# A change to a kernel

A Trainium2 kernel in Tile. Each change is traced through the code before it is run; then its result is given, and at the end why.

## The inputs

From the reference program:

~~~python
D_MODEL = 1024
BATCH = 1
SEQ = 2048
DEPTH = 1
D_INNER = D_MODEL
M_WIDTH = D_INNER // 2
M_HEADS = 4
M_HEAD_DIM = M_WIDTH // M_HEADS
H_WIDTH = D_INNER - M_WIDTH
H_GROUPS = 8
HYENA_ORDER = 2
N_DIR = 2
CHUNK = 128
FILTER_EMB = 33
FILTER_HIDDEN = 64
N_SIN = 3
DECAY_TARGET = 1e-2
FAST_DECAY_PCT = 0.3
SLOW_DECAY_PCT = 1.5
D_FF = 4 * D_MODEL
N_GATE = 2 * N_DIR * M_HEADS
EPS = 1e-6
OFF_MQ = 0
OFF_MK = OFF_MQ + M_WIDTH
OFF_HV = OFF_MK + M_WIDTH
OFF_HX1 = OFF_HV + H_WIDTH
OFF_HX2 = OFF_HX1 + H_WIDTH
N_CONV = OFF_HX2 + H_WIDTH
OFF_MV = N_CONV
OFF_MO = OFF_MV + M_WIDTH
OFF_GATE = OFF_MO + M_WIDTH
N_IN = OFF_GATE + N_GATE
kernel_name = "hybrid_mlstm_hyena_sandwich_block"
_drawn_inputs = setup_inputs
def setup_inputs(seed: int = 0) -> dict:
    key = jax.random.key(seed)
    ks = jax.random.split(key, 32)
    f32 = jnp.float32
    nrm = lambda k, shape, scale: jax.random.normal(k, shape, f32) * scale
    gain = lambda k, n: 1.0 + 0.05 * jax.random.normal(k, (n,), f32)
    i_bias = nrm(ks[6], (M_HEADS,), 0.1)
    f_bias = jnp.linspace(3.0, 6.0, M_HEADS, dtype=f32) + nrm(ks[7], (M_HEADS,), 0.1)
    i_bias_b = nrm(ks[8], (M_HEADS,), 0.1)
    f_bias_b = jnp.linspace(3.0, 6.0, M_HEADS, dtype=f32) + nrm(ks[9], (M_HEADS,), 0.1)
    return {
        "x": jax.random.normal(ks[0], (BATCH, SEQ, D_MODEL), f32),
        "norm_mix_pre": gain(ks[1], D_MODEL),
        "norm_mix_post": gain(ks[2], D_MODEL),
        "norm_mlp_pre": gain(ks[3], D_MODEL),
        "norm_mlp_post": gain(ks[4], D_MODEL),
        "w_in": nrm(ks[5], (D_MODEL, N_IN), D_MODEL ** -0.5),
        "b_gates": jnp.concatenate([i_bias, f_bias, i_bias_b, f_bias_b]),
        "conv_w": nrm(ks[10], (3, N_CONV), 3 ** -0.5),
        "conv_b": nrm(ks[11], (N_CONV,), 0.02),
        "mlstm_norm_w": gain(ks[12], M_WIDTH),
        "hyena_norm_w": gain(ks[13], H_WIDTH),
        "filt_w1": nrm(ks[14], (FILTER_EMB, FILTER_HIDDEN), FILTER_EMB ** -0.5),
        "filt_b1": nrm(ks[15], (FILTER_HIDDEN,), 0.02),
        "filt_w2": nrm(ks[16], (FILTER_HIDDEN, FILTER_HIDDEN), FILTER_HIDDEN ** -0.5),
        "filt_b2": nrm(ks[17], (FILTER_HIDDEN,), 0.02),
        "filt_w3": nrm(ks[18], (FILTER_HIDDEN, FILTER_HIDDEN), FILTER_HIDDEN ** -0.5),
        "filt_b3": nrm(ks[19], (FILTER_HIDDEN,), 0.02),
        "filt_w4": nrm(ks[20], (FILTER_HIDDEN, N_DIR * HYENA_ORDER * H_WIDTH), FILTER_HIDDEN ** -0.5),
        "filt_freq": 1.0 + 0.05 * jax.random.normal(ks[21], (N_SIN, FILTER_HIDDEN), f32),
        "filt_bias": nrm(ks[22], (HYENA_ORDER, H_WIDTH), 0.1),
        "w_out": nrm(ks[23], (D_INNER, D_MODEL), D_INNER ** -0.5),
        "w_mlp_in": nrm(ks[24], (D_MODEL, D_FF), D_MODEL ** -0.5),
        "w_mlp_out": nrm(ks[25], (D_FF, D_MODEL), D_FF ** -0.5),
    }
def setup_inputs(seed=0):
    import zlib
    import numpy as np
    out = dict(_drawn_inputs(seed))
    spreads = {}
    factors = {'filt_bias': 3.608}
    for name, (base, spread) in spreads.items():
        noise = np.random.default_rng([zlib.crc32(name.encode()), seed]).standard_normal(out[name].shape)
        drawn = base * np.exp(spread * noise) if base else spread * noise
        out[name] = __import__('jax').numpy.asarray(drawn.astype(out[name].dtype))
    for name, factor in factors.items():
        out[name] = (out[name] * factor).astype(out[name].dtype)
    return out
~~~

## The kernel

This version passes the check below. Parts that the changes do not touch are left out, as marked.

~~~python
import math
from contextlib import ExitStack
import numpy as np
import concourse.bass as bass
from concourse import mybir
F32 = mybir.dt.float32
F32R = mybir.dt.float32r
AF = mybir.ActivationFunctionType
ALU = mybir.AluOpType
AX = mybir.AxisListType
PSUM = bass.MemoryType.PSUM
DRAM = bass.MemoryType.DRAM
S = 2048
D = 1024
# ... lines 15 to 33 left out
    tp = 2.0 * np.pi
# ... lines 35 to 44 left out
    s1i = np.zeros((128, 2, 128))
# ... lines 46 to 53 left out
        s1i[q, 0, q] = wre.T / 4096
        s1i[q, 1, q] = wim.T / 4096
# ... lines 56 to 105 left out
    pos = np.arange(S, dtype=f32)[:, None]
# ... lines 107 to 117 left out
    pa, pb = p % 64, p // 64
    out["c_t"] = np.ascontiguousarray(-np.stack([tn[64 * pa + 2 * g + pb] for g in range(32)], axis=1))
    return out
class Builder:
    def __init__(self, nc, tc, io, out):
        self.nc, self.tc, self.io, self.out = nc, tc, io, out
        self.pe, self.dve, self.act, self.pool = nc.tensor, nc.vector, nc.scalar, nc.gpsimd
    def mm3(self, ps, w, x, first, last):
        pe = self.pe
        if not isinstance(x, tuple):
            pe.matmul(ps, w, x, start=first, stop=last)
            return
        pe.matmul(ps, w[1], x[0], start=first, stop=False)
        pe.matmul(ps, w[0], x[1], start=False, stop=False)
        pe.matmul(ps, w[0], x[0], start=False, stop=last)
    def split(self, hi, lo, src, eng_lo=None, eng_hi=None):
        eng_hi = eng_hi or self.act
        if eng_hi is self.act:
            self.act.copy(hi, src)
        else:
            eng_hi.tensor_copy(hi, src)
        (eng_lo or self.dve).tensor_tensor(lo, src, hi.bitcast(F32), ALU.subtract)
    def operand(self, wk, src, name, bufs, eng_lo=None, eng_hi=None, tags=None):
        if name not in SPLIT:
            return src
        tags = tags or ("hi" + name, "lo" + name)
        hi, lo = (wk.tile(list(src.shape), F32R, tag=t, name=t, bufs=n) for t, n in zip(tags, bufs))
        self.split(hi, lo, src, eng_lo, eng_hi)
        return hi, lo
    def stage_const(self, wk, name, src, shape, bufs):
        parts = name in SPLIT
        t = wk.tile(shape + [256 if parts else 128], F32R if parts else F32, tag="c" + name, name="c" + name, bufs=bufs)
        if parts:
            self.pool.dma_start(t, src)
        else:
            self.load(t, src)
        return t
    @staticmethod
    def pick(name, c):
        return (c[:, 0:128], c[:, 128:256]) if name in SPLIT else c
    @staticmethod
    def skew(n, lag, early, late, cost=1.0):
# ... lines 160 to 167 left out
    def weave(*parts):
        live = [[g, n, 0.0] for g, n in parts]
        while live:
            p = min(live, key=lambda q: q[2] / q[1])
            try:
                p[2] += next(p[0])
            except StopIteration:
                live.remove(p)
    def load(self, out, in_):
        self.nc.sync.dma_start(out, in_)
    def store(self, out, in_):
        self.nc.scalar.dma_start(out, in_)
    def rstd(self, pool, ss, n, w, tag):
        sd = pool.tile([128, w], F32, tag=tag + "_sd", name=tag + "_sd")
        self.act.activation(sd, ss, AF.Sqrt, scale=1.0 / n, bias=self.eps)
        r = pool.tile([128, w], F32, tag=tag + "_r", name=tag + "_r")
        self.dve.reciprocal(r, sd)
        return r
    def build(self):
        tc, nc = self.tc, self.nc
        with ExitStack() as c:
            cp = c.enter_context(tc.tile_pool(name="cp", bufs=1))
            dr = c.enter_context(tc.tile_pool(name="dr", bufs=1, space=DRAM))
            self.cp = cp
            self.eps = cp.tile([128, 1], F32, name="eps")
            nc.vector.memset(self.eps, EPS)
            self.eye = cp.tile([128, 128], F32, name="eye")
# ... lines 195 to 212 left out
            hp = hs.enter_context(tc.tile_pool(name="hp", bufs=1))
            self.hn = [[hp.tile([128, 8, 512], F32R, name=f"hn{b}{e}") for e in range(2)] for b in range(4)]
            with ExitStack() as c2:
                self.pw = pj.enter_context(tc.tile_pool(name="pwk", bufs=2))
                self.pp = pj.enter_context(tc.tile_pool(name="pps", bufs=4, space=PSUM))
                fk, fw, fp = (c2.enter_context(tc.tile_pool(name="kp", bufs=1, side="right")),
                              c2.enter_context(tc.tile_pool(name="kwk", bufs=2, side="right")),
                              c2.enter_context(tc.tile_pool(name="kps", bufs=2, space=PSUM, side="right")))
                conv = self.convolved(range(8, 20))
                with ExitStack() as c3:
                    self.weave((self.normalise(c3, conv), 45), (self.filter_net(fk, fw, fp), 35))
                fm = (c2.enter_context(tc.tile_pool(name="kmp", bufs=1, side="right")),
# ... lines 225 to 244 stand in the diff
            yield cost
            if i == 29:
                next(values)
        gen = self.gates()
        for i, cost in enumerate(values):
            yield cost
            if i >= 16 and i % 2 == 0:
# ... lines 252 to 260 stand in the diff
        w1 = kp.tile([66, 128], F32, name="w1")
        w23 = kp.tile([128, 2, 128], F32, name="w23")
        pool.memset(w1, 0.0)
        pool.memset(w23, 0.0)
        bf = kp.tile([128, 6], F32, name="bf")
        for i in range(2):
            o = 64 * i
            self.load(w1[33 * i:33 * i + 33, o:o + 64], io["filt_w1"])
# ... lines 269 to 275 left out
        for n in range(3):
            w = w1 if n == 0 else w23[:, n - 1, :]
            for q in range(4):
                cs = slice(q * 512, q * 512 + 512)
                rows = 66 if n == 0 else 128
# ... lines 281 to 284 left out
                yv = wk.tile([128, 512], F32, tag="kt", name="yv", bufs=3)
# ... lines 286 to 293 left out
        io, hid = self.io, self.hid
# ... lines 295 to 334 left out
                kt = wk.tile([128, 512], F32, tag="kt", name="kt", bufs=3)
# ... lines 336 to 355 left out
        io = self.io
        dve, act, pool = self.dve, self.act, self.pool
        wk, ps = pools
# ... lines 359 to 362 left out
            rd = wk.tile([128, 2, 512], F32, tag="rd", name="krd")
# ... lines 364 to 382 left out
    def norm_tile(self, wk, xt, wb, tag, bufs=2):
        ss = wk.tile([128, 1], F32, tag=tag + "ss", name="ss")
        xn = wk.tile([128, D], F32, tag=tag + "xn", name="xn", bufs=bufs)
        self.act.activation(xn, xt, AF.Square, accum_out=ss)
# ... lines 387 to 389 left out
    def transpose_split(self, ps, xn, hi, lo, c0, tag="tp", bufs=2):
        for half in range(2):
            pt = ps.tile([128, 512], F32, tag=tag, name="ptp", bufs=bufs).rearrange("p (q c) -> p q c", q=4)
            for q in range(4):
                k = 4 * half + q
                self.pe.transpose(pt[:, q, :], xn[:, 128 * k:128 * k + 128], self.eye)
            ho = hi[:, 4 * half:4 * half + 4, c0:c0 + 128]
            self.act.copy(ho, pt)
            self.dve.tensor_tensor(lo[:, 4 * half:4 * half + 4, c0:c0 + 128], pt, ho.bitcast(F32), ALU.subtract)
    def normalise(self, c, conv):
        tc, io = self.tc, self.io
        act, dve = self.act, self.dve
        wk = c.enter_context(tc.tile_pool(name="nwk", bufs=2))
        wb = wk.tile([128, D], F32, tag="wb", name="wb", bufs=1)
        xs = {}
        def fetch(t):
            xs[t] = wk.tile([128, D], F32, tag="xt", name="xt", bufs=4)
            self.load(xs[t], io["x"][0, 128 * t:128 * t + 128, :])
# ... lines 408 to 419 left out
                ss = wk.tile([128, 2], F32, tag="ss", name="ss")
                for i in range(2):
                    junk = wk.tile([128, D], F32, tag="junk", name="junk", bufs=1)
# ... lines 423 to 437 left out
        def fetch(q):
            raw = self.pw.tile([128, 520], F32, tag="wf", name="wf")[:, 0:nk * n].rearrange("p (k c) -> p k c", k=nk)
            self.load(raw, wv[:, nk * q:nk * q + nk, c0:c0 + n])
            return raw
        def chunk(raw):
            w = [self.pw.tile([128, 520], F32R, tag=f"w{e}", name=f"w{e}", bufs=4)[:, 0:nk * n]
                 .rearrange("p (k c) -> p k c", k=nk) for e in range(2)]
            self.split(w[0], w[1], raw)
            return w
# ... lines 447 to 454 left out
        io, wk, hn, cw = self.io, self.pw, self.hn, self.cw
# ... lines 456 to 510 left out
    def values_project(self):
        wk, act, dve, N = self.pw, self.act, self.dve, 260
        raws, chunks = {}, {}
        def fetch(g, q):
            raws[g, q] = self.in_weights(2560 + N * g, N)[0](q)
        def chunk(g, q):
            chunks[g, q] = self.in_weights(2560 + N * g, N)[1](raws.pop((g, q)))
        bg = self.cp_bg
        self.load(bg, self.io["b_gates"].partition_broadcast(128))
        fetch(3, 0)
        fetch(3, 1)
        yield 0.0
        self.gtile = wk.tile([128, 512], F32, tag="yc", name="gtile")
        self.gin = self.gtile[:, 0:256].rearrange("p (k c) -> p k c", k=2)
        chunk(3, 0)
        fetch(3, 2)
        chunk(3, 1)
        fetch(3, 3)
        chunk(3, 2)
        chunk(3, 3)
        for g in (3, 2, 1, 0):
            w = [chunks.pop((g, q)) for q in range(4)]
            for t in range(16):
                pt = self.pp.tile([128, 512], F32, tag="pp", name="pt")[:, 0:N]
                for k in range(8):
                    self.mm3(pt, self.hn_tile(t, k), self.row_block(w, k), k == 0, k == 7)
# ... lines 537 to 543 left out
                self.store(self.vo[128 * t:128 * t + 128, N * g:N * g + n], st[:, 0:n])
                if g == 3:
                    for d in range(2):
                        c0 = 8 * d
                        dve.tensor_tensor(self.gin[:, :, 64 * d + (15 - t if d else t):64 * d + 64:16],
                                          pt[:, n + c0:n + c0 + 8].rearrange("p (k h) -> p k h", k=2),
                                          bg[:, c0:c0 + 8].rearrange("p (k h) -> p k h", k=2), ALU.add)
                if g > 0:
                    if t in (4, 10):
                        fetch(g - 1, t // 10)
                    if t == 15:
                        chunk(g - 1, 0)
                        fetch(g - 1, 2)
                        chunk(g - 1, 1)
                        fetch(g - 1, 3)
                        chunk(g - 1, 2)
                        chunk(g - 1, 3)
                yield 2.7
    def gates(self):
        io, dt = self.io, self.dt
        pe, dve, act = self.pe, self.dve, self.act
        st_d = dt([128, 2], "st_d")
# ... lines 566 to 571 left out
        st, ms, sr, mr, gm, dc = self.small
# ... lines 573 to 584 left out
        act.activation(e, e, AF.Exp, scale=-1.0)
# ... lines 586 to 612 left out
        tmp, quant = rc, (r, e, u, l1)
        dve.tensor_scalar(mt, cm, ms[:, 0:1], None, ALU.max)
        act.activation(e, mt, AF.Exp, scale=-1.0, bias=ms[:, 0:1])
        dve.tensor_tensor(tmp, bc, mt, ALU.add)
        act.activation(u, tmp, AF.Exp, scale=-1.0)
        dve.tensor_tensor(gm, bc[:, 127:128], ms[:, 1:2], ALU.subtract)
        act.activation(l1, r, AF.Exp, bias=gm)
        dve.tensor_scalar(l1, l1, KSCALE, None, ALU.mult)
        act.activation(dc, gm, AF.Exp, bias=ms[:, 0:1])
# ... lines 622 to 631 left out
        pt = bank()
# ... lines 633 to 636 left out
        yield
        pt = bank()[:, 0, :]
        pe.matmul(pt[:, 0:64], rev, cm[:, 64:128], start=True, stop=True)
        dve.tensor_copy(cm[:, 64:128], pt[:, 0:64])
        yield
        pt = bank()[:, 0, :]
        pe.transpose(pt, cm, self.eye)
# ... lines 644 to 664 stand in the diff
                self.weights(*divmod(ready, 4))
                ready += 1
            steps = [s for s in (2 * ch - 12, 2 * ch - 11) if h < 3 and 0 <= s < 15]
            if n < 64:
                if steps:
                    self.state_step(h + 1, steps[0])
# ... lines 671 to 691 stand in the diff
        if "v" in which:
            v = m["v"] = wk.tile([128, 16, 129], F32, tag="v", name="v")
            self.load(v[:, :, 0:128], self.vo[:, 128 * h:128 * h + 128].rearrange("(c p) d -> p c d", p=128))
            self.pool.memset(v[:, :, 128:129], 1.0)
        if "q" in which:
# ... lines 697 to 704 stand in the diff
        m["kt", g] = wk.tile([128, 4, 128], F32, tag="ktr", name="ktr", bufs=4)
        self.act.copy(m["kt", g], pt)
    def state_step(self, h, step):
        m, wk, pool = self.mh[h], self.mwk, self.pool
        if step == 0:
            m["st"] = [wk.tile([128, 16, 129], F32, tag=f"st{d}", name=f"st{d}") for d in range(2)]
            pool.memset(m["st"][0][:, 0, :], 0.0)
# ... lines 712 to 718 stand in the diff
        if step == 0:
            weighted(0, 0)
            weighted(1, 3)
# ... lines 722 to 728 stand in the diff
                           start=True, stop=True)
        for d in range(2):
            ch = step if d == 0 else 15 - step
            col = 64 * d + 16 * h + step
            nxt = ch + 1 if d == 0 else ch - 1
            self.dve.scalar_tensor_tensor(sts[d][:, nxt, :], sts[d][:, ch, :], self.decay[:, col:col + 1], pv[:, d, :],
                                          ALU.mult, ALU.add)
    def weights(self, h, g):
        m, wk, pool = self.mh[h], self.mwk, self.pool
        mv = self.mrow.rearrange("(d r) t -> d r t", d=2)
        mb = m["mb", g] = wk.tile([128, 2, 4, 128], F32, tag="mb", name="mb", bufs=3)
# ... lines 740 to 746 stand in the diff
    def scores(self, h, ch):
        m, wk, ps, pe, act = self.mh[h], self.mwk, self.mps, self.pe, self.act
# ... lines 749 to 759 stand in the diff
        for d in range(2):
            col = 64 * d + 16 * h + ch
            act.activation(bs[:, d, :], pb[:, d, :], AF.Copy, scale=self.qt[:, 1, col:col + 1])
        for d in range(2):
            col = 64 * d + 16 * h + ch
            act.activation(mb[:, d, i, :], mb[:, d, i, :], AF.Exp, scale=-1.0, bias=self.qt[:, 0, col:col + 1])
        if i == 3:
            pm = m["pm", g] = wk.tile([128, 2, 4, 128], F32, tag="pm", name="pm")
            self.dve.scalar_tensor_tensor(pm, pS.unsqueeze(1).to_broadcast([128, 2, 4, 128]), KSCALE, mb,
                                          ALU.mult, ALU.mult)
    def values(self, h, ch):
# ... lines 771 to 788 stand in the diff
        ss = m["ss"]
        def denominators():
            ex = self.qt[:, 2, :].rearrange("p (d r) -> p r d", d=2)[:, 16 * h + 4 * g:16 * h + 4 * g + 4, :]
            nd = num[:, :, :, 128]
            dve.scalar_tensor_tensor(den, nd, -1.0, nd, ALU.mult, ALU.max)
            dve.tensor_tensor(den, den, ex, ALU.max)
            dve.reciprocal(den, den)
        def quotients():
            dve.tensor_tensor(nv, nv, den.unsqueeze(3).to_broadcast([128, 4, 2, 128]), ALU.mult)
        def gated():
            pool.tensor_tensor(hs, num[:, :, 0, 0:128], num[:, :, 1, 0:128], ALU.add)
            pool.tensor_tensor(hs, hs, m["o", g], ALU.mult)
        def squares():
            act.activation(sq, hs, AF.Square)
# ... lines 803 to 809 stand in the diff
                                   m["r"][:, c:c + 4].unsqueeze(2).to_broadcast([128, 4, 128]), ALU.mult)
        def stored():
            self.store(self.ym[:, 128 * h:128 * h + 128].rearrange("(c p) d -> p c d", p=128), ht)
# ... lines 813 to 815 left out
        self.later += [(self.now + t, f) for t, f in enumerate(work) if f]
    def hyena(self, pools):
        nc, io, tc, dt = self.nc, self.io, self.tc, self.dt
        pe, dve, act, pool = self.pe, self.dve, self.act, self.pool
        wk, ps = pools
        d1 = [dt([32, 128, 512], f"d1{o}") for o in range(2)]
        d2 = [dt([32, 128, 512], f"d2{o}") for o in range(2)]
        s1 = self.stage_const(wk, "s1", io["c_s1"], [128, 2], 1)
        s1i = self.stage_const(wk, "s1i", io["c_s1i"], [128, 2], 1)
        def bank(name):
            return ps.tile([128, 512], F32, tag="h", name=name)
        def pair(tag, bufs=2):
# ... lines 828 to 837 left out
        def fetch(h):
            ut = wk.tile([128, 512], F32, tag="us", name="ut")
            self.load(ut, self.vp[0][h])
            return self.operand(wk, ut, "s1", (2, 2), eng_lo=pool)
        yield from self.skew(16, 1, fetch, lambda h, u: first(0, h, u), 1.7)
        yield 6.0
        for o in range(2):
# ... lines 845 to 883 left out
            def gate(h):
                rd = pair("rd")
                self.load(rd, d2[o][2 * h:2 * h + 2].rearrange("r p c -> p r c"))
                xg = wk.tile([128, 512], F32, tag="us", name="xg")
                self.load(xg, self.vp[1][h])
                py = bank("py")
                for r in range(2):
                    x = self.operand(wk, rd[:, r, :], "s1i", (2, 2))
                    self.mm3(py, self.pick("s1i", s1i[:, r]), x, r == 0, r == 1)
                zt = wk.tile([128, 512], F32, tag="zz", name="zt", bufs=4)
                dve.tensor_tensor(zt, py, xg, ALU.mult)
                return self.operand(wk, zt, "s1", (2, 2), eng_lo=pool)
            yield from self.skew(16, 2, gate, lambda h, u: first(1, h, u), 3.4)
            yield 6.0
# ... lines 898 to 904 stand in the diff
        r = self.rstd(wk, s1, D, 1, tag)
        for e in range(2):
            cs = slice(512 * e, 512 * e + 512)
            self.dve.scalar_tensor_tensor(tmp[e], src[e], r, wb[:, cs], ALU.mult, ALU.mult)
            self.pool.tensor_tensor(res[:, cs], tmp[e], res[:, cs], ALU.add)
# ... lines 910 to 1003 stand in the diff
            def up(fc, hm, between):
# ... lines 1005 to 1014 stand in the diff
                               for e in range(2)])
                    self.split(w2[f][0], w2[f][1], wf, eng_lo=pool)
                    gh.append(wk.tile([128, 1024], F32R, tag=f"gh{f}", name="gh", bufs=1 + (f == 0)))
# ... lines 1018 to 1024 stand in the diff
                        rl = wk.tile([128, 512], F32, tag="rl", name="rl")
                        act.activation(rl, pt, AF.Relu)
                        dve.tensor_tensor(rl, rl, rl, ALU.mult)
                        self.split(gh[f][:, cs], gl[f][:, cs], rl)
                        between(2 * f + b)
                return gh, gl, w2
            def down(fc, t, g, acc):
                gh, gl, w2 = g
                ts = slice(128 * t, 128 * t + 128)
                for e in range(2):
                    cs = slice(512 * e, 512 * e + 512)
                    po = ps.tile([128, 512], F32, tag="mo", name="mo", bufs=3)
# ... lines 1037 to 1043 left out
            def finish(h, acc):
                xt = wk.tile([128, D], F32, tag="xt", name="xr", bufs=3)
                self.load(xt, self.x1[h])
                parts = (acc[:, 0, :], acc[:, 1, :])
                self.post(wk, parts, wb2, parts, xt, "fo")
                for b, dst in enumerate(self.rows(self.out[0], h)):
                    self.store(dst, xt[32 * b:32 * b + 32, :])
            def rescale(h):
                xt = wk.tile([128, D], F32, tag="xt", name="xt", bufs=3)
# ... lines 1053 to 1057 left out
            for half in range(2):
                acc = None
                for fc in range(n):
                    g = up(fc, hm, lambda i: [finish(t, old[t]) for t in (2 * i, 2 * i + 1)] if fc == 0 and half else None)
                    if fc == 0:
                        acc = [wp.tile([128, 2, 512], F32, tag=f"acc{t}", name=f"acc{t}") for t in range(8)]
                    if fc == n - 1 and half == 0:
                        hm = self.hm_tiles(hp)
                        xn = rescale(8)
# ... lines 1067 to 1073 stand in the diff
                    for t in range(8):
                        down(fc, t, g, acc)
                        if fc == n - 1:
                            finish(8 + t, acc[t])
    def hm_tiles(self, hp):
        return [[hp.tile([128, 8, 512], F32R, tag=f"hm{b}{e}", name=f"hm{b}{e}") for e in range(2)] for b in range(2)]
_INS = ["x", "norm_mix_pre", "norm_mix_post", "norm_mlp_pre", "norm_mlp_post", "w_in", "b_gates", "conv_w", "conv_b",
        "mlstm_norm_w", "hyena_norm_w", "filt_w1", "filt_b1", "filt_w2", "filt_b2", "filt_w3", "filt_b3", "filt_w4",
        "filt_freq", "filt_bias", "w_out", "w_mlp_in", "w_mlp_out"]
def kernel(**inputs):
# ... lines 1084 to 1087 left out
    arrays, io = {}, {}
    host = {n: np.ascontiguousarray(inputs[n]) for n in _INS}
    host.update(host_constants())
    for name, a in host.items():
        full = f"in_{name}_dram"
        arrays[full] = a
        io[name] = nc.dram_tensor(full, a.shape, mybir.dt.from_np(a.dtype), kind="ExternalInput").ap()
# ... lines 1095 to 1099 left out
~~~

## The check

Each version is built for the chip and then run in the instruction-level simulator with its race detector on. The run must end, and the outputs must be finite and agree with the reference within bounds. A version can fail by a data race, a semaphore race, a deadlock, NaN or inf, wrong values, a read of memory that it has not written, or a refusal by the build. The simulator fills memory that was never written with NaN and refuses most reads of bytes that still belong to an earlier tile. Tile gives a tile its slot at its first write; tiles of one tag take their slots in the order in which the code first writes them, while other ready work may be reordered; a deadlock over slots is found when the kernel is built.

## Change 1, to the kernel above

~~~diff
--- before.py
+++ after.py
@@ -225,20 +225,36 @@
                       c2.enter_context(tc.tile_pool(name="kmw", bufs=2, side="right")),
                       c2.enter_context(tc.tile_pool(name="kmps", bufs=1, space=PSUM, side="right")))
                 self.weave((conv, 250), (self.filters(fw, fm, fp), 125))
-            with ExitStack() as c2:
-                hyp = (c2.enter_context(tc.tile_pool(name="hwk", bufs=2, side="right")),
-                       c2.enter_context(tc.tile_pool(name="hps", bufs=3, space=PSUM, side="right")))
-                self.weave((self.project_rest(), 357), (self.long_conv(hyp), 310))
+            hy, early, late, ms = (c.enter_context(ExitStack()) for _ in range(4))
+            hyp = (hy.enter_context(tc.tile_pool(name="hwk", bufs=2, side="right")),
+                   hy.enter_context(tc.tile_pool(name="hps", bufs=3, space=PSUM, side="right")))
+            self.weave((self.project_rest(), 357), (self.long_conv(hyp, hy, early), 330))
             pj.close()
             hs.close()
-            with ExitStack() as c2:
-                for _ in self.mlstm(c2):
-                    pass
-            hp = c.enter_context(tc.tile_pool(name="hmp", bufs=1))
+            self.mtail = late.enter_context(tc.tile_pool(name="mtail", bufs=2, side="right"))
+            self.mwk = ms.enter_context(tc.tile_pool(name="mwk", bufs=2))
+            self.mps = ms.enter_context(tc.tile_pool(name="mps", bufs=5, space=PSUM))
+            rest = self.mlstm()
+            ms.close()
+            self.mpk.close()
+            oc = ExitStack()
+            out = self.out_proj(oc)
+            next(out)
+            rest()
+            late.close()
+            early.close()
+            hp = c.enter_context(tc.tile_pool(name="hmp", bufs=1, side="right"))
+            self.hmp = hp
             self.r1 = hp.tile([128, 16], F32, name="r1")
-            hm = self.hm_tiles(hp)
-            self.out_proj(hm)
-            self.mlp(hp, hm)
+            self.wb1 = hp.tile([128, D], F32, name="wb1")
+            self.load(self.wb1, self.io["norm_mlp_pre"].partition_broadcast(128))
+            self.hm = self.hm_tiles(hp)
+            self.w1p = c.enter_context(tc.tile_pool(name="w1p", bufs=2, side="right"))
+            self.h1p = c.enter_context(tc.tile_pool(name="h1p", bufs=2, space=PSUM, side="right"))
+            for _ in out:
+                pass
+            oc.close()
+            self.mlp()
     def project_rest(self):
         values = self.values_project()
         for i, cost in enumerate(self.convolved(range(8))):
@@ -252,9 +268,19 @@
                 next(gen, None)
         for _ in gen:
             pass
-    def long_conv(self, pools):
+    def long_conv(self, pools, hy, early):
         yield from self.spectra(pools)
         yield from self.hyena(pools)
+        hy.close()
+        self.mearly = early.enter_context(self.tc.tile_pool(name="mearly", bufs=1, side="right"))
+        self.mpk = early.enter_context(ExitStack())
+        self.mps0 = self.mpk.enter_context(self.tc.tile_pool(name="mps0", bufs=1, space=PSUM, side="right"))
+        self.mh = [{} for _ in range(4)]
+        self.head_loads(0, "kvq")
+        yield 4.0
+        for g in (0, 3, 1, 2):
+            self.turned(0, g)
+            yield 1.0
     def filter_net(self, kp, wk, ps):
         io = self.io
         pe, dve, act, pool = self.pe, self.dve, self.act, self.pool
@@ -644,21 +670,14 @@
         dve.tensor_copy(mt, pt)
         self.store(self.mrow, mt)
         yield
-    def mlstm(self, c):
-        wk = self.mwk = c.enter_context(self.tc.tile_pool(name="mwk", bufs=2))
-        self.mps = c.enter_context(self.tc.tile_pool(name="mps", bufs=1, space=PSUM))
-        self.mh = [{} for _ in range(4)]
+    def mlstm(self):
         LAG = 5
-        self.head_loads(0, "kvq")
-        self.head_loads(1, "kq")
-        for g in (0, 1, 2, 3):
-            self.turned(0, g)
+        self.head_loads(1, "kvq")
         for step in range(15):
             self.state_step(0, step)
-            yield 0.6
         ready = 0
         self.later = []
-        for n in range(64 + LAG + 10):
+        for n in range(64 + LAG):
             self.now = n
             h, ch = divmod(n, 16)
             while ready < 16 and ready <= (n + 6) // 4:
@@ -671,21 +690,28 @@
                 self.scores(h, ch)
                 if h < 3 and 2 <= ch < 6:
                     self.turned(h + 1, (0, 3, 1, 2)[ch - 2])
-                if ch == 15 and h < 2:
-                    self.head_loads(h + 2, "kq")
-            if LAG <= n < 64 + LAG:
+            if LAG <= n:
                 self.values(*divmod(n - LAG, 16))
             if len(steps) > 1:
                 self.state_step(h + 1, steps[1])
-            if n % 16 == LAG and h < 3:
-                self.head_loads(h + 1, "v")
-            for t, f in self.later:
-                if t <= n:
-                    f()
-            self.later = [w for w in self.later if w[0] > n]
-            yield 1.6 if n < 64 + LAG else 0.5
+            if n == 8:
+                self.head_loads(2, "kvq")
+            if n == 32:
+                self.head_loads(3, "kq")
+            if n == 32 + LAG:
+                self.head_loads(3, "v")
+            self.issue(n)
+        def rest():
+            for n in range(64 + LAG, 64 + LAG + 10):
+                self.issue(n)
+        return rest
+    def issue(self, n):
+        for t, f in self.later:
+            if t <= n:
+                f()
+        self.later = [w for w in self.later if w[0] > n]
     def head_loads(self, h, which):
-        wk, m = self.mwk, self.mh[h]
+        wk, m = self.mwk if h else self.mearly, self.mh[h]
         if "k" in which:
             m["k"] = wk.tile([128, S], F32, tag="k", name="k")
             self.load(m["k"], self.qk[1][h])
@@ -697,8 +723,8 @@
             m["q"] = wk.tile([128, S], F32, tag="q", name="q")
             self.load(m["q"], self.qk[0][h])
     def turned(self, h, g):
-        m, wk = self.mh[h], self.mwk
-        pt = self.mps.tile([128, 512], F32, tag="m", name="ptk", bufs=6).rearrange("p (c e) -> p c e", c=4)
+        m, wk = self.mh[h], self.mearly
+        pt = self.mps0.tile([128, 512], F32, tag="kt", name="ptk").rearrange("p (c e) -> p c e", c=4)
         for i in range(4):
             cc = (4 * g + i) * 128
             self.pe.transpose(pt[:, i, :], m["k"][:, cc:cc + 128], self.eye)
@@ -712,7 +738,7 @@
             pool.memset(m["st"][1][:, 15, :], 0.0)
         v, sts = m["v"], m["st"]
         def weighted(d, g):
-            m["vw", d, g] = wk.tile([128, 4, 129], F32, tag=f"vw{d}", name=f"vw{d}", bufs=2)
+            m["vw", d, g] = self.mearly.tile([128, 4, 129], F32, tag=f"vw{d}", name=f"vw{d}", bufs=2)
             c0 = 64 * d + 16 * h + 4 * g
             pool.tensor_tensor(m["vw", d, g], v[:, 4 * g:4 * g + 4, :],
                                self.qt[:, 3, c0:c0 + 4].unsqueeze(2).to_broadcast([128, 4, 129]), ALU.mult)
@@ -722,7 +748,7 @@
         if step % 4 == 0 and step < 12:
             weighted(0, step // 4 + 1)
             weighted(1, 2 - step // 4)
-        pv = self.mps.tile([128, 512], F32, tag="m", name="pv", bufs=6)[:, 0:258].rearrange("p (d e) -> p d e", d=2)
+        pv = self.mps.tile([128, 512], F32, tag="m", name="pv")[:, 0:258].rearrange("p (d e) -> p d e", d=2)
         for d in range(2):
             ch = step if d == 0 else 15 - step
             self.pe.matmul(pv[:, d, :], m["kt", ch // 4][:, ch % 4, :], m["vw", d, ch // 4][:, ch % 4, :],
@@ -740,7 +766,7 @@
         for d in range(2):
             r0 = 16 * h + 4 * g
             self.load(mb[:, d], mv[d, r0:r0 + 4, :].partition_broadcast(128))
-        o = m["o", g] = wk.tile([128, 4, 128], F32, tag="o", name="o", bufs=3)
+        o = m["o", g] = self.mtail.tile([128, 4, 128], F32, tag="o", name="o", bufs=3)
         self.load(o, self.vo[512 * g:512 * g + 512, 512 + 128 * h:640 + 128 * h].rearrange("(c p) d -> p c d", p=128))
         pool.affine_select(mb[:, 0], mb[:, 0], [[0, 4], [1, 128]], ALU.is_ge, BIG, base=0, channel_multiplier=-1)
         pool.affine_select(mb[:, 1], mb[:, 1], [[0, 4], [-1, 128]], ALU.is_ge, BIG, base=0, channel_multiplier=1)
@@ -749,11 +775,11 @@
         g, i = divmod(ch, 4)
         q, k, sts = m["q"], m["k"], m["st"]
         if i == 0:
-            m["S"] = ps.tile([128, 4, 128], F32, tag="s", name="pS", bufs=2)
+            m["S"] = self.mps0.tile([128, 4, 128], F32, tag="s", name="pS", bufs=2)
         mb, pS = m["mb", g], m["S"]
         cs = slice(128 * ch, 128 * ch + 128)
         pe.matmul(pS[:, i, :], k[:, cs], q[:, cs], start=True, stop=True)
-        pb = ps.tile([128, 512], F32, tag="m", name="pb", bufs=6)[:, 0:258].rearrange("p (d e) -> p d e", d=2)
+        pb = ps.tile([128, 512], F32, tag="m", name="pb")[:, 0:258].rearrange("p (d e) -> p d e", d=2)
         bs = m["bs", ch] = wk.tile([128, 2, 129], F32, tag="bs", name="bs", bufs=7)
         for d in range(2):
             pe.matmul(pb[:, d, :], q[:, cs], sts[d][:, ch, :], start=True, stop=True)
@@ -771,18 +797,18 @@
         m, wk, ps, pe, act, dve, pool = self.mh[h], self.mwk, self.mps, self.pe, self.act, self.dve, self.pool
         g, i = divmod(ch, 4)
         if ch == 0:
-            m["ht"] = wk.tile([128, 16, 128], F32, tag="ht", name="ht")
-            m["ss"] = wk.tile([128, 16], F32, tag="ss", name="ss")
+            m["ht"] = self.mtail.tile([128, 16, 128], F32, tag="ht", name="ht")
+            m["ss"] = self.mtail.tile([128, 16], F32, tag="ss", name="ss")
         if i == 0:
-            m["num"] = wk.tile([128, 4, 2, 129], F32, tag="num", name="num")
+            m["num"] = self.mtail.tile([128, 4, 2, 129], F32, tag="num", name="num")
         num, pm, ht = m["num"], m["pm", g], m["ht"]
-        pa = ps.tile([128, 512], F32, tag="m", name="pa", bufs=6)[:, 0:258].rearrange("p (d e) -> p d e", d=2)
+        pa = ps.tile([128, 512], F32, tag="m", name="pa")[:, 0:258].rearrange("p (d e) -> p d e", d=2)
         for d in range(2):
             pe.matmul(pa[:, d, :], pm[:, d, i, :], m["v"][:, ch, :], start=True, stop=True)
         dve.tensor_tensor(num[:, i], pa, m["bs", ch], ALU.add)
         if i < 3:
             return
-        den = wk.tile([128, 4, 2], F32, tag="den", name="den")
+        den = self.mtail.tile([128, 4, 2], F32, tag="den", name="den")
         hs = ht[:, 4 * g:4 * g + 4, :]
         nv = num[:, :, :, 0:128]
         sq = num[:, 0:2].rearrange("p c d e -> p (c d e)")[:, 0:512]
@@ -803,7 +829,7 @@
         def sums():
             dve.tensor_reduce(ss[:, 4 * g:4 * g + 4], sq.rearrange("p (c e) -> p c e", c=4), AX.X, ALU.add)
         def roots():
-            m["r"] = self.rstd(wk, ss, 128, 16, "mr")
+            m["r"] = self.rstd(self.mtail, ss, 128, 16, "mr")
         def scaled():
             for c in range(0, 16, 4):
                 pool.tensor_tensor(ht[:, c:c + 4, :], ht[:, c:c + 4, :],
@@ -898,7 +924,7 @@
     def post(self, wk, src, wb, tmp, res, tag):
         ss = wk.tile([128, 2], F32, tag=tag + "ss", name="pss")
         for e in range(2):
-            junk = wk.tile([128, 512], F32, tag="junk2", name="junk2", bufs=1)
+            junk = wk.tile([128, 512], F32, tag="junk", name="junk", bufs=1) if tmp[e] is src[e] else tmp[e]
             self.act.activation(junk, src[e], AF.Square, accum_out=ss[:, e:e + 1])
         s1 = wk.tile([128, 1], F32, tag=tag + "s1", name="ps1")
         self.dve.tensor_tensor(s1, ss[:, 0:1], ss[:, 1:2], ALU.add)
@@ -910,94 +936,123 @@
     def rows(self, ap, h):
         v = ap.rearrange("(a h b) c -> h b a c", a=32, h=16)
         return [v[h, b] for b in range(4)]
-    def out_proj(self, hm):
+    def out_proj(self, c):
+        tc, io = self.tc, self.io
+        pe, dve, act, pool = self.pe, self.dve, self.act, self.pool
+        wp = c.enter_context(tc.tile_pool(name="owp", bufs=1))
+        wk = c.enter_context(tc.tile_pool(name="owk", bufs=2))
+        ps = c.enter_context(tc.tile_pool(name="ops", bufs=2, space=PSUM))
+        s1i = self.stage_const(wp, "s1i", io["c_s1i"], [128, 2], 1)
+        wo = [wp.tile([128, 8, D], F32R, name=f"wo{e}") for e in range(2)]
+        wb = wp.tile([128, D], F32, name="wbo")
+        ss1 = wp.tile([128, 16], F32, name="ss1")
+        yw = wp.tile([128, 8], F32, name="yw")
+        for i, n in enumerate(("mlstm_norm_w", "hyena_norm_w")):
+            self.load(yw[:, 4 * i:4 * i + 4], io[n].rearrange("(k p) -> p k", p=128))
+        def scratch(name):
+            return wk.tile([128, D], F32, tag="x1", name=name, bufs=3)
+        def weight(k):
+            wf = scratch("wf")
+            self.load(wf, io["w_out"][128 * k:128 * k + 128, :])
+            act.activation(wo[0][:, k, :], wf, AF.Copy, scale=yw[:, k:k + 1])
+            dve.scalar_tensor_tensor(wo[1][:, k, :], wf, yw[:, k:k + 1], wo[0][:, k, :].bitcast(F32),
+                                     ALU.mult, ALU.subtract)
+        def gate(h):
+            rd = scratch("rd").rearrange("p (r c) -> p r c", r=2)
+            self.load(rd, self.d2[2 * h:2 * h + 2].rearrange("r p c -> p r c"))
+            xg = wk.tile([128, 512], F32, tag="xg", name="xg", bufs=1)
+            self.load(xg, self.vp[2][h])
+            zt = wk.tile([128, 512], F32, tag="yz", name="yz")
+            py = ps.tile([128, 512], F32, tag="tp", name="py")
+            for r in range(2):
+                x = self.operand(wk, rd[:, r, :], "s1i", (2, 2))
+                self.mm3(py, self.pick("s1i", s1i[:, r]), x, r == 0, r == 1)
+            dve.tensor_tensor(zt, py, xg, ALU.mult)
+            act.activation(xg, zt, AF.Square)
+            ss = wk.tile([128, 8], F32, tag="hss", name="hss")
+            dve.tensor_reduce(ss, xg.rearrange("p (g c) -> p g c", c=64), AX.X, ALU.add)
+            rr = self.rstd(wk, ss, 64, 8, "hr")
+            zg = zt.rearrange("p (g c) -> p g c", c=64)
+            pool.tensor_tensor(zg, zg, rr.unsqueeze(2).to_broadcast([128, 8, 64]), ALU.mult)
+            return zt
+        def turned(src, tag):
+            y = [wk.tile([128, 4, 128], F32R, tag=f"{tag}{e}", name=f"{tag}{e}") for e in range(2)]
+            pt = ps.tile([128, 512], F32, tag="tp", name="ptp").rearrange("p (q c) -> p q c", q=4)
+            for q in range(4):
+                pe.transpose(pt[:, q, :], src[:, 128 * q:128 * q + 128], self.eye)
+            self.split(y[0], y[1], pt)
+            return y
+        def mixed(h):
+            yt = wk.tile([128, 512], F32, tag="ym", name="ymt")
+            for b, src in enumerate(self.rows(self.ym, h)):
+                self.load(yt[32 * b:32 * b + 32, :], src)
+            return turned(yt, "yhm")
+        def part(po, y, k0):
+            for e in range(2):
+                cs = slice(512 * e, 512 * e + 512)
+                for k in range(4):
+                    self.mm3(po[e], (y[0][:, k, :], y[1][:, k, :]), (wo[0][:, k0 + k, cs], wo[1][:, k0 + k, cs]),
+                             k0 == 4 and k == 0, k0 == 0 and k == 3)
+        def banks():
+            return [ps.tile([128, 512], F32, tag=f"po{e}", name=f"po{e}") for e in range(2)]
+        def finish(h, po):
+            xt = wk.tile([128, D], F32, tag="xt", name="xt")
+            for b, src in enumerate(self.rows(io["x"][0], h)):
+                self.load(xt[32 * b:32 * b + 32, :], src)
+            x1 = scratch("x1")
+            self.post(wk, po, wb, (x1[:, 0:512], x1[:, 512:1024]), xt, "po")
+            self.store(self.x1[h], xt)
+            act.activation(x1, xt, AF.Square, accum_out=ss1[:, h:h + 1])
+            act.activation(ss1[:, h:h + 1], ss1[:, h:h + 1], AF.Sqrt, scale=1.0 / D, bias=self.eps)
+            dve.reciprocal(self.r1[:, h:h + 1], ss1[:, h:h + 1])
+            if h < 8:
+                dve.scalar_tensor_tensor(x1, xt, self.r1[:, h:h + 1], self.wb1, ALU.mult, ALU.mult)
+                return x1
+        zs, pos = {}, {}
+        zs[0] = gate(0)
+        for k in (4, 5, 6, 7):
+            weight(k)
+        zs[1] = gate(1)
+        self.load(wb, io["norm_mix_post"].partition_broadcast(128))
+        pos[0] = banks()
+        part(pos[0], turned(zs.pop(0), "yhz"), 4)
+        for k in range(4):
+            weight(k)
+        yield
+        ym = {0: mixed(0)}
+        yz, xns = {}, {}
+        for i in range(18):
+            if i + 2 < 16:
+                zs[i + 2] = gate(i + 2)
+            if i + 1 < 16:
+                yz[i + 1] = turned(zs.pop(i + 1), "yhz")
+                ym[i + 1] = mixed(i + 1)
+            if i < 16:
+                if i > 0:
+                    pos[i] = banks()
+                    part(pos[i], yz.pop(i), 4)
+                part(pos[i], ym.pop(i), 0)
+                xns[i] = finish(i, pos.pop(i))
+            if 2 <= i and i - 2 < 8:
+                self.transpose_split(ps, xns.pop(i - 2), *self.hm[(i - 2) // 4], 128 * ((i - 2) % 4))
+            if i == 13:
+                wf = scratch("wf1").rearrange("p (k f) -> p k f", k=8)
+                self.load(wf, self.io["w_mlp_in"].rearrange("(k p) f -> p k f", p=128)[:, :, 0:128])
+                self.w1_first = self.mlp_weights(wf)
+            yield
+    def mlp_weights(self, wf):
+        w1 = [self.w1p.tile([128, 8, 128], F32R, tag=f"w1{e}", name=f"w1{e}") for e in range(2)]
+        self.split(w1[0], w1[1], wf, eng_lo=self.pool)
+        return w1
+    def mlp(self):
         tc, nc, io = self.tc, self.nc, self.io
-        pe, dve, act, pool = self.pe, self.dve, self.act, self.pool
-        with ExitStack() as c:
-            wp = c.enter_context(tc.tile_pool(name="owp", bufs=1))
-            wk = c.enter_context(tc.tile_pool(name="owk", bufs=2))
-            ps = c.enter_context(tc.tile_pool(name="ops", bufs=2, space=PSUM))
-            s1i = self.stage_const(wp, "s1i", io["c_s1i"], [128, 2], 1)
-            wo = [wp.tile([128, 8, D], F32R, name=f"wo{e}") for e in range(2)]
-            wb = wp.tile([128, D], F32, name="wbo")
-            self.load(wb, io["norm_mix_post"].partition_broadcast(128))
-            wb1 = wp.tile([128, D], F32, name="wbm")
-            self.load(wb1, io["norm_mlp_pre"].partition_broadcast(128))
-            ss1 = wp.tile([128, 16], F32, name="ss1")
-            yw = wp.tile([128, 8], F32, name="yw")
-            for i, n in enumerate(("mlstm_norm_w", "hyena_norm_w")):
-                self.load(yw[:, 4 * i:4 * i + 4], io[n].rearrange("(k p) -> p k", p=128))
-            def weight(k):
-                wf = wk.tile([128, D], F32, tag="x1", name="wf")
-                self.load(wf, io["w_out"][128 * k:128 * k + 128, :])
-                act.activation(wo[0][:, k, :], wf, AF.Copy, scale=yw[:, k:k + 1])
-                dve.scalar_tensor_tensor(wo[1][:, k, :], wf, yw[:, k:k + 1], wo[0][:, k, :].bitcast(F32),
-                                         ALU.mult, ALU.subtract)
-            def gate(h):
-                rd = wk.tile([128, 2, 512], F32, tag="rd", name="rd")
-                self.load(rd, self.d2[2 * h:2 * h + 2].rearrange("r p c -> p r c"))
-                xg = wk.tile([128, 512], F32, tag="xg", name="xg")
-                self.load(xg, self.vp[2][h])
-                yt = wk.tile([128, D], F32, tag="yt", name="yt", bufs=3)
-                for b, src in enumerate(self.rows(self.ym, h)):
-                    self.load(yt[32 * b:32 * b + 32, 0:512], src)
-                py = ps.tile([128, 512], F32, tag="py", name="py", bufs=1)
-                for r in range(2):
-                    x = self.operand(wk, rd[:, r, :], "s1i", (2, 2))
-                    self.mm3(py, self.pick("s1i", s1i[:, r]), x, r == 0, r == 1)
-                zt = yt[:, 512:1024]
-                dve.tensor_tensor(zt, py, xg, ALU.mult)
-                act.activation(xg, zt, AF.Square)
-                ss = wk.tile([128, 8], F32, tag="hss", name="hss")
-                dve.tensor_reduce(ss, xg.rearrange("p (g c) -> p g c", c=64), AX.X, ALU.add)
-                rr = self.rstd(wk, ss, 64, 8, "hr")
-                zg = zt.rearrange("p (g c) -> p g c", c=64)
-                pool.tensor_tensor(zg, zg, rr.unsqueeze(2).to_broadcast([128, 8, 64]), ALU.mult)
-                return yt
-            def project(h, yt):
-                xt = wk.tile([128, D], F32, tag="xt", name="xt")
-                for b, src in enumerate(self.rows(io["x"][0], h)):
-                    self.load(xt[32 * b:32 * b + 32, :], src)
-                yh = [wk.tile([128, 8, 128], F32R, tag=f"yh{e}", name=f"yh{e}") for e in range(2)]
-                self.transpose_split(ps, yt, yh[0], yh[1], 0)
-                po = [ps.tile([128, 512], F32, tag=f"po{e}", name=f"po{e}") for e in range(2)]
-                for e in range(2):
-                    cs = slice(512 * e, 512 * e + 512)
-                    for k in range(8):
-                        self.mm3(po[e], (yh[0][:, k, :], yh[1][:, k, :]), (wo[0][:, k, cs], wo[1][:, k, cs]),
-                                 k == 0, k == 7)
-                x1 = wk.tile([128, D], F32, tag="x1", name="x1")
-                self.post(wk, po, wb, (x1[:, 0:512], x1[:, 512:1024]), xt, "po")
-                self.store(self.x1[h], xt)
-                act.activation(x1, xt, AF.Square, accum_out=ss1[:, h:h + 1])
-                self.act.activation(ss1[:, h:h + 1], ss1[:, h:h + 1], AF.Sqrt, scale=1.0 / D, bias=self.eps)
-                dve.reciprocal(self.r1[:, h:h + 1], ss1[:, h:h + 1])
-                if h < 8:
-                    dve.scalar_tensor_tensor(x1, xt, self.r1[:, h:h + 1], wb1, ALU.mult, ALU.mult)
-                return x1
-            def prepare(h, xn):
-                if h < 8:
-                    self.transpose_split(ps, xn, *hm[h // 4], 128 * (h % 4))
-            for k in range(8):
-                weight(k)
-            yts, xns = {}, {}
-            for i in range(18):
-                if i < 16:
-                    yts[i] = gate(i)
-                if 1 <= i < 17:
-                    xns[i - 1] = project(i - 1, yts.pop(i - 1))
-                if i >= 2:
-                    prepare(i - 2, xns.pop(i - 2))
-    def mlp(self, hp, hm):
-        tc, nc, io = self.tc, self.nc, self.io
+        hp, hm, wb = self.hmp, self.hm, self.wb1
         pe, dve, act, pool = self.pe, self.dve, self.act, self.pool
         FC = 2
         with ExitStack() as c:
             wp = c.enter_context(tc.tile_pool(name="mwp", bufs=1))
             wk = c.enter_context(tc.tile_pool(name="mlwk", bufs=2))
             ps = c.enter_context(tc.tile_pool(name="mlps", bufs=2, space=PSUM))
-            wb = wp.tile([128, D], F32, name="wb1")
-            self.load(wb, io["norm_mlp_pre"].partition_broadcast(128))
             wb2 = wp.tile([128, D], F32, name="wb2")
             self.load(wb2, io["norm_mlp_post"].partition_broadcast(128))
             w1v = io["w_mlp_in"].rearrange("(k p) f -> p k f", p=128)
@@ -1005,10 +1060,12 @@
                 gh, gl, w2 = [], [], []
                 for f in range(FC):
                     ff = fc * FC + f
-                    wf = wk.tile([128, 8, 128], F32, tag="wf", name="wf")
-                    self.load(wf, w1v[:, :, 128 * ff:128 * ff + 128])
-                    w1 = [wk.tile([128, 8, 128], F32R, tag=f"w1{e}", name=f"w1{e}") for e in range(2)]
-                    self.split(w1[0], w1[1], wf, eng_lo=pool)
+                    if self.w1_first:
+                        w1, self.w1_first = self.w1_first, None
+                    else:
+                        wf = wk.tile([128, 8, 128], F32, tag="wf", name="wf")
+                        self.load(wf, w1v[:, :, 128 * ff:128 * ff + 128])
+                        w1 = self.mlp_weights(wf)
                     wf = wk.tile([128, D], F32, tag="wf", name="wf2")
                     self.load(wf, io["w_mlp_out"][128 * ff:128 * ff + 128, :])
                     w2.append([wk.tile([128, D], F32R, tag=f"w2{f}{e}", name=f"w2{e}", bufs=1 + (f == 0))
@@ -1018,7 +1075,7 @@
                     gl.append(wk.tile([128, 1024], F32R, tag=f"gl{f}", name="gl", bufs=1 + (f == 0)))
                     for b in range(2):
                         cs = slice(512 * b, 512 * b + 512)
-                        pt = ps.tile([128, 512], F32, tag="h1", name="h1")
+                        pt = self.h1p.tile([128, 512], F32, tag="h1", name="h1")
                         for k in range(8):
                             self.mm3(pt, (w1[0][:, k, :], w1[1][:, k, :]), (hm[b][0][:, k, :], hm[b][1][:, k, :]),
                                      k == 0, k == 7)
@@ -1067,7 +1124,7 @@
                         for t in range(8):
                             nxt = rescale(9 + t) if t < 7 else None
                             down(fc, t, g, acc)
-                            self.transpose_split(ps, xn, *hm[t // 4], 128 * (t % 4), bufs=1)
+                            self.transpose_split(ps, xn, *hm[t // 4], 128 * (t % 4))
                             xn = nxt
                         old = acc
                         continue
~~~

### Trace

1. Hunks in order.
 - `build`: pools go into stacks `hy`, `early`, `late`, `ms`, `oc`. `out_proj` becomes a generator, started before `rest()`. The weave weight of `long_conv` goes from 310 to 330.
 - `long_conv`: closes `hwk`/`hps`, opens `mearly` and `mps0`, then loads and transposes head 0.
 - `mlstm`: new load times for heads 1 to 3, with a deferred `rest`.
 - `head_loads`, `turned`, `state_step`, `weights`, `scores`, `values`: tiles move to `mearly`, `mtail` and `mps0`.
 - `post`: the square goes into `tmp[e]`.
 - `out_proj`: split into y and z halves, rows 4 to 7 of `wo` accumulated first.
 - `mlp`: `w1p`, `h1p` and `wb1` shared; "tp" with two buffers.

2. PSUM banks.
 - During the weave: `pps` 5 + `hps` 3 = 8, then 5 + `mps0` (kt 1, s 2) = 8.
 - `mlstm`: `mps` 5 + 3 = 8.
 - `out_proj`: `ops` has tp, po0, po1 at 2 each = 6; `h1p` adds 2 = 8, after `self.mpk.close()`.
 - `mlp`: mo 3 + tp 2 + h1 2 = 7.
 All fit in 8.

3. Stack order. On the right in SBUF `mearly` lies under `mtail`, and `late.close()` comes before `early.close()`. `mpk` holds only PSUM. On the left `mwk` closes before `owp` opens. `hmp` opens on the right only after both are closed. The nesting is consistent.

4. SBUF while `out_proj` runs.
 - `owp`: 65536 (wo) + 4096 (wb) + s1i 1024 or 2048 + about 100.
 - `owk` without s1i operands: x1 12288, xg 2048, yz 4096, yhz 8192, yhm 8192, ym 4096, xt 8192 = 47104; small tiles add about 400.
 - `hmp`: 65536 + 4096 + 64 = 69696. `w1p`: 16384.
 - With s1i unsplit: 70756 + 47504 + 69696 + 16384 = 204340 bytes. With s1i in `SPLIT`: 9216 more, 213556.
 The usable size is about 208 KiB. The definition of `SPLIT` is left out. A clue is in the costs. The `skew` that calls `first` is priced 1.7. At 213 ns per 512-column pass, two fp32 products of four passes each would be 1.7 µs, if fp32 takes four passes (the Trainium skill does not say), and six split passes would be 1.28. The `gate` loop at 3.4 agrees with unsplit. About 8.5 KB then remains for `cp`: the eye takes 512 and `qt` 2048 if it lies there. This probably fits, but the deciding line is not shown.

5. SBUF at `next(out)`. `mearly`: 8192 + 8256 + 8192 + 8192 + 8256 = 41088. `mtail`: o 6144, ht 16384, num 8256, small about 450 = 31234. With 118260 of `owp` and `owk` the total is 190582, which fits.

6. Does `head_loads(0, "kvq")` in `long_conv` read DRAM bytes before they are stored? `self.vo[:, 0:128]` is written in `values_project` by group 0, and the groups run `(3, 2, 1, 0)`, so it is the last written. The weave picks the lower ratio of cost to weight. The loads come once `long_conv` has about its total less 8. If the totals were exactly 357 and 330, the loads would come at 322/330 = 0.976, with `project_rest` near 348 and about three tiles unstored. If the convolved steps were 32 at 5.2 each (24 passes of 512 columns; 48 of these would give the 250 of the earlier weave), `project_rest` would total 166 + 173 = 339. Its last tile is then taken from ratio 0.943, before 0.976. The yields of `convolved` and `spectra` are left out, so this stays open. It is the one dangerous spot in the ordering.

7. Loads for later heads.
 - Head 3's k and q at n = 32 take head 1's slots, last read by `scores(1, 15)` at n = 31.
 - Its v comes at n = 37, after `values(1, 15)` at n = 36. `state_step(3, 0)` runs at ch = 6, n = 38, and `turned(3, ...)` from n = 34.
 - Head 2 loads at n = 8 into the second `mwk` slots, since head 0 sits in `mearly`; it is first needed at n = 18.
 Each is written before use.

8. `ktr` has four slots. Head 1's first is needed at n = 2, after the 15 state steps of head 0. Head 2's is needed at n = 18, after head 1's steps end at n = 13. `vw` keeps two slots per direction.

9. Does `rest()` touch closed pools? The printed closures use `num`, `den`, `ht`, `ss`, `m["o", g]` and the tiles of `rstd(self.mtail, ...)`, all in `mtail`, plus `qt`, `self.eps` and the DRAM tile `self.ym`. `late.close()` follows `rest()`. The pool is still live.

10. Accumulation. `part(po, y, 4)` starts with `k0 == 4 and k == 0`, and `part(po, y, 0)` stops at `k == 3`. Each `po{e}` tile fills one bank, so no other group clears its written bits. `wo` rows 4 to 7 match `hyena_norm_w` in `yw[:, 4:8]`. For h = 0 the first half is emitted before the yield and the second after it, in the same tile.

11. Slots of tag "x1" (three). In iteration i, `x1(i-2)` and `x1(i-1)` are live. `rd(i+2)` takes the third and frees it after its products, then `x1(i)` takes it. Slots come from a free pool, so nothing waits on itself. yz, yhz, yhm and ym each have at most two live. `wf1` at i = 13 comes when no xn is kept.

12. `mixed(0)` reads `self.ym` after the yield, so after the stores traced in `rest()`. `self.hm`, `wb1` and `r1` are set before the generator resumes. In `post`, `tmp[e]` is x1 in SBUF and is overwritten later by the product. In the MLP the same tuple makes `is` true and `junk` is used. `w1_first` stays in `w1p`, consumed once.

13. Forecast. Slot order, banks, accumulation and closures hold. The riskiest new access is the load of `vo` for head 0 inside the weave. It is safe only if `project_rest` is exhausted by then, which the cost estimate of step 6 favours but no printed line proves; failing that, it would be a read of unwritten memory. Next is the space total, which depends on `SPLIT`. A pass is the likelier result.

Verdict before the run: it passes the check (chance of passing: 64 in 100).

### Result

The version produced NaN or inf.

~~~text
NonfiniteError: vo_83 has 163840 nan elements, 62.5%
~~~

## Trying a fix

Step 6 found it: 163840 at 62.5% means a read of 262144 elements, 2048 rows by 128 columns, head 0's v in `vo`. Ten of group 0's sixteen tiles were untraced. The repair traces this load after the weave; k, which `turned` needs, and q can stay.

~~~diff
--- before.py
+++ after.py
@@ -277,5 +277,5 @@
         self.mps0 = self.mpk.enter_context(self.tc.tile_pool(name="mps0", bufs=1, space=PSUM, side="right"))
         self.mh = [{} for _ in range(4)]
-        self.head_loads(0, "kvq")
+        self.head_loads(0, "kq")
         yield 4.0
         for g in (0, 3, 1, 2):
@@ -673,4 +673,5 @@
     def mlstm(self):
         LAG = 5
+        self.head_loads(0, "v")
         self.head_loads(1, "kvq")
         for step in range(15):
~~~

When `mlstm` starts, the weave has exhausted `project_rest`, so every `vo` store precedes the load and Tile orders them. `turned` needs only k, and `state_step(0, 0)` still follows v. The tile keeps its tag and pool `mearly`, open until after `rest()`, so no space is added. The risk left is a second fault in the reordered `out_proj` or the shared MLP pools, which the first could have hidden. Chance of passing: 88 in 100.

The patched version passed the check.

The run confirms that tracing head 0's v load after the weave removes the NaN; the patched version was not run on a chip. The patch cures the fault. It gives up that load's place inside the weave, while k, q and the four `turned` calls stay there. The line after `self.weave((self.project_rest(), 357), (self.long_conv(hyp, hy, early), 330))` in `build` would serve as well.

## Why change 1 failed

Tile takes dependencies from the accesses already traced, so a store emitted after a load cannot feed it. `weave` orders its two generators by cost ratio alone. Before the change `mlstm` issued this load only once the weave had exhausted both.

A chip would be harmed. The stores are emitted after the load, so `v` would take whatever those scratch bytes held. This was not run.

The trace in hindsight. Step 6 found the exact place and then let it go. It derived "about three tiles unstored" from the totals 357 and 330, but preferred a guess of "5.2 each" for the convolved steps, built from matmul passes, which put the last tile at ratio 0.943.

The weight 250 of the earlier weave fits that figure, but the weight of `project_rest` itself argues against it. The weave gives `project_rest` 357, and 64 tiles at 2.7 take 172.8, leaving 184.2, or about 5.75 per step for 32 steps. The old weight of `long_conv` was 310 without the loads. Against the new 330 the loads fall near 310/330 = 0.939, where `project_rest` stands near 335: some 22 units, about eight tiles, are missing. This takes each weight for its generator's total and 32 for the count of convolved steps, which rests on left-out lines. The run showed ten.

The new tail yields only 4.0 + 4 × 1.0 = 8, while the weight rose by 20, which moves the load earlier. Step 13 weighed the open place as favourable although no line ordered it. The space total left open in step 4 did not matter: the patched version uses the same pools and passes.

To carry over. When a load of DRAM scratch moves into one of two generators woven by cost estimates, find the last store to those columns in the other generator. Sum the yields before each, divide by that generator's weave weight, and compare. A weight is not a generator's total, so where the yields are only estimated, take the order as unproven and trace the load after the weave.
